# A change to a kernel

A Trainium2 kernel in raw Bass. Each change is traced through the code before it is run; then its result is given, and at the end why.

## The inputs

From the reference program:

~~~python
D_MODEL = 1024
BATCH = 1
SEQ = 256
DEPTH = 2
HEAD_DIM = 64
D_MIX = D_MODEL
POOL_WIDTH = D_MIX // 4
POOL_WINDOWS = (2, 4, 8, 16)
POOL_GROUP = POOL_WIDTH // len(POOL_WINDOWS)
MOBA_WIDTH = D_MIX // 4
MOBA_HEADS = MOBA_WIDTH // HEAD_DIM
MOBA_BLOCK = 256
MOBA_TOPK = 3
MOBA_QCHUNK = 32
DIL_WIDTH = D_MIX // 4
DIL_HEADS = DIL_WIDTH // HEAD_DIM
DILATIONS = ((128, 1), (512, 4), (2048, 16))
CONV_WIDTH = D_MIX - POOL_WIDTH - MOBA_WIDTH - DIL_WIDTH
CONV_KERNEL = 31
ROPE_THETA = 500000.0
ROPE_DIMS = HEAD_DIM // 4
D_FF = 2816
RMS_EPS = 1e-6
LN_EPS = 1e-5
NEG_INF = -1e30
OFF_POOL = 0
OFF_MOBA = OFF_POOL + POOL_WIDTH
OFF_DIL = OFF_MOBA + 3 * MOBA_WIDTH
OFF_CONV = OFF_DIL + 3 * DIL_WIDTH
D_IN = OFF_CONV + 2 * CONV_WIDTH
GRID_W = 64
CTX_LEN = 256
EPS = 1e-6
NEG_INF_2 = -1e30
MIX_WIDTH = D_MODEL
A_GROUPS = 4
A_CHUNK = 128
A_WIDTH = MIX_WIDTH // 2
A_GDIM = A_WIDTH // A_GROUPS
B_HEADS = 8
B_WIDTH = MIX_WIDTH - A_WIDTH
B_HDIM = B_WIDTH // B_HEADS
def setup_inputs(seed=0):
    out = dict(first_inputs(seed))
    for name, value in second_inputs(seed + 1).items():
        if name != "x":
            out[name + "_2"] = value
    return out
def setup_inputs(seed=0):
    import zlib
    import numpy as np
    out = dict(_drawn_inputs(seed))
    spreads = {}
    factors = {'conv_b': 6.396,
     'conv_ln_b': 8.0,
     'a_b_s_2': 3.235,
     'a_v_g_2': 5.624,
     'b_rpb_2': 6.343,
     'c_q_g_2': 8.0,
     'c_k_g_2': 8.0,
     'conv_b_2': 5.417}
    for name, (base, spread) in spreads.items():
        noise = np.random.default_rng([zlib.crc32(name.encode()), seed]).standard_normal(out[name].shape)
        drawn = base * np.exp(spread * noise) if base else spread * noise
        out[name] = __import__('jax').numpy.asarray(drawn.astype(out[name].dtype))
    for name, factor in factors.items():
        out[name] = (out[name] * factor).astype(out[name].dtype)
    return out
~~~

## The kernel

This version passes the check below. Parts that the changes do not touch are left out, as marked.

~~~python
from contextlib import ExitStack
import numpy as np
import concourse.bass as bass
from concourse import mybir
F = mybir.dt.float32
R = mybir.dt.float32r
I32 = mybir.dt.int32
ACT = mybir.ActivationFunctionType
ALU = mybir.AluOpType
AX = mybir.AxisListType.X
MUL, ADD, SUB = ALU.mult, ALU.add, ALU.subtract
DEPTH = 2
# ... lines 13 to 22 left out
    at, out = 0, {}
# ... lines 24 to 29 left out
        self.sem, self.step, self.count, self.at, self.known = sem, step, 0, {}, False
    def tick(self, key):
        self.count += self.step
        self.also(key)
        return self.sem, self.step
# ... lines 35 to 50 left out
def weight_order():
# ... lines 52 to 60 left out
    for l in range(DEPTH):
# ... lines 62 to 64 left out
        else:
            out += [("w_qkv", j) for j in (0, 1, 4, 2, 3, 5)]
            out += [("w_out_c", j) for j in range(4)]
# ... lines 68 to 71 left out
def program(nc, a, out):
    with ExitStack() as ctx:
        def sb(name, shape, dt=F):
            return ctx.enter_context(nc.sbuf_tensor("s_" + name, shape, dt))
        raw = sb("raw", [128, SLOTS, 2048])
        wh = sb("wh", [128, SLOTS, 2048], R)
        wl = sb("wl", [128, SLOTS, 2048], R)
        X = sb("X", [128, 2, 8, 256])
        xx = sb("xx", [128, 2, 8, 512], R)
        xh, xl = xx[:, 0, :, :], xx[:, 1, :, :]
        big = sb("big", [128, 11264])
        hh = sb("hh", [128, 2, 512], R)
        hl = sb("hl", [128, 2, 512], R)
        tmp = sb("tmp", [128, 6, 512])
        aux = sb("aux", [128, 2, 512])
        ropes = sb("ropes", [128, 2, 256])
        ca_at, ca_n = columns(C_ALL)
        c1_at, c1_n = columns(C_ONE)
        c2_at, c2_n = columns(C_TWO)
        v_at, v_n = columns(VECS)
        ca = sb("ca", [128, ca_n])
        cb = sb("cb", [128, max(c1_n, c2_n)])
        vec = sb("vec", [128, v_n])
        st = sb("st", [128, 8, 16])
# ... lines 96 to 101 stand in the diff
        ps = [ctx.enter_context(nc.psum_tensor(f"ps{i}", [128, 512], F)) for i in range(8)]
        gain_dram = nc.dram_tensor("gain_dram", [4, 16, 128], F).ap()
        signals = []
        def signal(name, step=1):
            signals.append(Signal(ctx.enter_context(nc.semaphore("s_" + name)), step))
            return signals[-1]
        vec_in, ca_in, pos_in = (signal(n, 16) for n in ("vec_in", "ca_in", "pos_in"))
        norm_in, x_in = signal("norm_in", 16), [signal(f"x_in{i}", 16) for i in range(2)]
        first_raw = [signal(f"first_raw{i}", 16) for i in range(2)]
        cb_in, ctx_in, out_done = (signal(n, 16) for n in ("cb_in", "ctx_in", "out_done"))
        raw_in = [signal(f"raw_in{i}", 16) for i in range(SLOTS)]
        ada_in = [signal(f"ada_in{i}", 16) for i in range(2)]
        bias_in = [signal(f"bias_in{i}", 16) for i in range(4)]
        gains_out, gains_copied = signal("gains_out", 16), signal("gains_copied")
        gain_in = {key: signal("gain_in_" + "".join(map(str, key)), 16) for key in
                   ("final", ("m", 0, 0), ("m", 0, 1), ("f", 0, 0), ("f", 0, 1), ("m", 1, 0))}
        product = signal("product")
        w_high, x_high, squared, rooted = (signal(n) for n in ("w_high", "x_high", "squared", "rooted"))
        gated, copied, exped, turned = (signal(n) for n in ("gated", "copied", "exped", "turned"))
        half, shifted, table = (signal(n) for n in ("half", "shifted", "table"))
        evened = signal("evened")
        w_low, x_low, summed, scaled = (signal(n) for n in ("w_low", "x_low", "summed", "scaled"))
        normed, hidden, resid, tapped = (signal(n) for n in ("normed", "hidden", "resid", "tapped"))
# ... lines 125 to 130 stand in the diff
        rows_in, rows_summed = signal("rows_in", 16), signal("rows_summed")
        multiplied, folded = signal("multiplied"), signal("folded")
        def const(name):
            i, n = ca_at[name]
            return ca[:, i:i + n]
        def one(name):
            i, n = c1_at[name]
            return cb[:, i:i + n]
# ... lines 139 to 146 left out
        def pair(ap):
            return ap.rearrange("p (a t) -> p a t", t=256)
        def both(t):
            return t.unsqueeze(1).to_broadcast([128, 2, 256])
        def T(i):
            return tmp[:, i, :]
# ... lines 153 to 156 left out
        order = weight_order()
        unit = {nj: u for u, nj in enumerate(order)}
        four = unit["ffn2_down", 11]
        place, taken_from, given_to, last, now = [], [], {}, {}, -1
        for u, (name, j) in enumerate(order):
            if u == unit["w_out_c", 3]:
                last[3] = unit["w_qkv", 5]
            p = min(range(4 if u < four and name != "w_out" or u >= unit["w_out_c", 3] else 3),
# ... lines 165 to 185 left out
        def out_both(k, lo):
            return xh[:, k, lo:lo + 256], xl[:, k, lo:lo + 256]
# ... lines 188 to 194 left out
        Ys = [by_token(big[:, 2048 * q:2048 * q + 2048]) for q in range(2)]
# ... lines 196 to 209 left out
        before = {("mix", 0): ("ffn1", 0), ("ffn2", 0): ("mix", 0), ("ffn1", 1): ("ffn2", 0), ("mix", 1): ("ffn1", 1),
                  ("ffn2", 1): ("mix", 1), ("final", 0, 0): ("ffn2", 1)}
        def gain(s, k):
            return v({"mix": "mix_norm"}.get(s[0], s[0] + "_norm"), 8 * s[1] + k)
        def ada_buf(f):
            return big[:, 5632 + 2048 * (f % 2):7680 + 2048 * (f % 2)]
        hc = big[:, 0:572].rearrange("p (c t) -> p c t", t=286)
        yc = big[:, 572:1084].rearrange("p (c t) -> p c t", t=256)
        qk = {n: big[:, 1084 + 512 * i:1596 + 512 * i] for i, n in enumerate(("qd", "kd", "qm", "km"))}
        vs = {n: big[:, 3132 + 512 * i:3644 + 512 * i].rearrange("p (a f) -> p a f", f=256)
              for i, n in enumerate(("vd", "vm"))}
        U = big[:, 9728:10272].rearrange("p (c t) -> p c t", t=272)
        W1 = big[:, 10272:10816].rearrange("p (c t) -> p c t", t=272)
        W2 = aux[:, :, :].rearrange("p a t -> p (a t)")[:, 0:544].rearrange("p (c t) -> p c t", t=272)
        cos1, sin1 = ropes[:, 0, :], ropes[:, 1, :]
        strips = big[:, 10816:11136]
        strip_c = strips[:, 22:278].rearrange("p (k n) -> p k n", k=8)
        def c_strip(k, i):
            return strips[:, 32 * k + 22 - 2 * i:32 * k + 54 - 2 * i]
        def ones_strip(v):
            return strips[:, 283 - v:315 - v]
        rows = X[:, 1, :, :]
# ... lines 232 to 237 stand in the diff
        Ke = big[:, 2048:4096].rearrange("p (c t) -> p c t", t=512)
        Ve = big[:, 4096:6144].rearrange("p (a f) -> p a f", f=512)
        Ue = big[:, 6144:8192].rearrange("p (c t) -> p c t", t=512)
        VA = big[:, 8192:10240].rearrange("p (a f) -> p a f", f=512)
        bias_at = [aux[:, 0, :], aux[:, 1, :], big[:, 10240:10752], big[:, 10752:11264]]
        Qo = big[:, 0:2048].rearrange("p (c t) -> p c t", t=256)
        Ko = big[:, 2048:3072].rearrange("p (c t) -> p c t", t=512)
        Vo = big[:, 3072:4096].rearrange("p (a f) -> p a f", f=256)
        k_places = [big[:, 10240:10752], big[:, 10752:11264], cb[:, 768:1280], cb[:, 1280:1792]]
# ... lines 247 to 340 left out
        def even_heads():
            heads = []
            for h in range(16):
                rb, c, ctx_ = 64 * (h % 2), h % 8 // 2, h // 8
                heads.append({
                    "keys": 256 if ctx_ else 512,
                    "mask": None if ctx_ else lambda q, h=h: pair(bias_at[h % 4])[:, q, :],
# ... lines 348 to 351 left out
                    "qk_in": [copied["even", "qk", 7, 1]], "v_in": [copied["even", "v", h % 8 // 4, 1]]})
            return Attention(
                "even", heads, [big[:, 8192 + 512 * i:8704 + 512 * i] for i in range(4)],
                [tmp[:, 2 * i:2 * i + 2, :].rearrange("p a t -> p (a t)") for i in range(2)],
                lambda p: out_both(4 + p % 4, 256 * (p // 4)), (0, 1, 2, 3), (4, 5), (6, 7))
        def odd_heads():
            heads = []
            for h in range(16):
                kv, rb, c = h // 4, 64 * (h % 2), h // 2
                heads.append({
                    "keys": 512, "mask": None,
                    "q": lambda q, rb=rb, c=c: Qo[rb:rb + 64, c, 128 * q:128 * q + 128],
                    "k": k_places[kv][rb:rb + 64, :],
# ... lines 365 to 371 stand in the diff
                [big[:, 8192 + 1024 * i:9216 + 1024 * i] for i in range(2)],
                lambda p: out_both(p, 0), (4, 5, 6, 7), (0, 1), (2, 3))
        def sync(sp):
            def load(*which):
                for name, j in which:
                    u = unit[name, j]
                    if u >= SLOTS:
                        sp.wait_ge(*w_low[u - SLOTS])
                    sp.dma_start(raw[:, u % SLOTS, :], a[name][j]).then_inc(*raw_in[u % SLOTS].tick(u))
            first, second = a[order[0][0]][order[0][1]], a[order[1][0]][order[1][1]]
            sp.dma_start(raw[:, 0, 0:1024], first[:, 0:1024]).then_inc(*first_raw[0].tick(0))
            sp.dma_start(X[:, 1, 0:4, :], a["x"][:, 0:4, :]).then_inc(*x_in[0].tick(0))
            sp.dma_start(X[:, 1, 4:8, :], a["x"][:, 4:8, :]).then_inc(*x_in[1].tick(0))
            sp.dma_start(raw[:, 0, 1024:2048], first[:, 1024:2048]).then_inc(*raw_in[0].tick(0))
            sp.dma_start(ca[:, :], a["c_all"]).then_inc(*ca_in.tick(0))
            sp.dma_start(raw[:, 1, 0:1024], second[:, 0:1024]).then_inc(*first_raw[1].tick(1))
            sp.dma_start(raw[:, 1, 1024:2048], second[:, 1024:2048]).then_inc(*raw_in[1].tick(1))
            load(*order[2:3])
            sp.dma_start(ropes[:, 0, :].bitcast(I32), a["pos"]).then_inc(*pos_in.tick(0))
            load(*order[3:4])
            load(*order[4:7])
            sp.dma_start(ada_buf(0), a["w_ada"][0]).then_inc(*ada_in[0].tick(0))
            load(*order[7:9])
            sp.dma_start(ada_buf(1), a["w_ada"][1]).then_inc(*ada_in[1].tick(1))
            load(*order[9:10])
            sp.dma_start(cb[:, 0:c1_n], a["c_one"]).then_inc(*cb_in.tick("one"))
            second = unit["ffn2_gate", 12] + 3
            load(*order[10:second])
            sp.wait_ge(*product[("mix", 1), "out", 3])
            sp.dma_start(cb[:, 0:c2_n], a["c_two"]).then_inc(*cb_in.tick("two"))
            sp.dma_start(X[:, 1, :, :], a["ctx"]).then_inc(*ctx_in.tick(0))
            wo = unit["w_out_ab", 0]
            load(*order[second:wo + 1])
            sp.wait_ge(*resid["pre", 0, 0, 3])
            for h in range(4):
                sp.dma_start(bias_at[h], a["bias"][h]).then_inc(*bias_in[h].tick(h))
            load(*order[wo + 1:wo + 3])
# ... lines 409 to 415 stand in the diff
            sp.wait_ge(*out_done[3])
        def tensor(pe):
            freed = {}
            def claim(b):
                if b in freed:
                    pe.wait_ge(*freed[b])
            def mm(o, lhsT, rhs, start, stop):
                return pe.matmul(o, lhsT, rhs, start=start, stop=stop, skip_group_check=True)
            def mm3(o, lh, ll, rh, rl, start, stop):
                mm(o, ll, rh, start, False)
                mm(o, lh, rl, False, False)
                return mm(o, lh, rh, False, stop)
            def idle_products(b, n, values):
                claim(b)
                for _ in range(n):
                    mm(ps[b][:, 0:256], values[:, 0:128], values, True, True)
            def x_cols(k, lo, n):
                return xh[:, k, lo:lo + n], xl[:, k, lo:lo + n]
            def w_cols(u, k, lo, n):
                return wide(wh, u)[:, k, lo:lo + n], wide(wl, u)[:, k, lo:lo + n]
            def chunks(u, banks, keys, N, x_waits=None, k_major=False, lo=0, aside={}, at=None, last=True):
                pe.wait_ge(*w_low[u])
                one_bank = len(banks) == 1
                for b in banks:
                    if at is None or at[1]:
                        claim(b)
                steps = [(k, c) for k in range(8) for c in range(2)] if k_major else \
                    [(k, c) for c in range(2) for k in range(8)]
                for n, (k, c) in enumerate(steps):
                    if n in aside:
                        aside[n]()
# ... lines 447 to 452 left out
                    m = mm3(ps[b][:, off:off + N], *w_cols(u, k, 128 * c, 128), *x_cols(k, lo, N), start, k == 7)
# ... lines 454 to 457 left out
            def halves(u, banks, key, x_waits=None, aside={}):
                pe.wait_ge(*w_low[("first half", u) if u < 2 else u])
                for b in banks:
                    claim(b)
                steps = [(k, c) for k in range(8) for c in range(2)] if x_waits or u == 1 else \
                    [(k, c) for c in range(2) for k in range(8)]
                for n, (k, c) in enumerate(steps):
# ... lines 465 to 471 left out
                    W, L = w_cols(u, k, 128 * c, 128)
# ... lines 473 to 477 left out
            def tokens(u, banks, keys, tiles, x_waits=None, together=False, aside={}, last=True, source=None):
# ... lines 479 to 484 left out
                for n, (k, i) in enumerate(steps):
# ... lines 486 to 494 left out
                    W, L = w_cols(u, k, 0, 256)
# ... lines 496 to 549 left out
            def spread(key, t, b, after):
                pe.wait_ge(*scaled[key, "diag"])
                claim(b)
                mm(ps[b][:, 0:256], const("mean256"), T(t)[:, 0:256], True, True).then_inc(*product.tick((key, "rs")))
# ... lines 554 to 580 left out
            def bound_turn(B, *ps_):
                for p in ps_:
                    b = turn_bank[B][p]
                    claim(b)
                    pe.wait_ge(*normed[norm_of(B), p // 2 * 2 + 1])
# ... lines 586 to 589 left out
                    m.then_inc(*product.tick((norm_of(B), "turn", p)))
                    freed[b] = x_low[norm_of(B), p]
            def ctx_tokens(i):
# ... lines 593 to 597 left out
                m.then_inc(*product.tick(("ctx tokens", i)))
                freed[b] = copied["ctx tokens", i]
            def turn(s, p):
                b = p
                prev = before[s]
                claim(b)
                pe.wait_ge(*resid[prev, p if prev[0] == "mix" else 2 * (p // 2) + 1])
                for t in range(2):
                    for c in range(2):
                        m = pe.transpose(ps[b][:, 256 * c + 128 * t:256 * c + 128 * t + 128],
                                         Xt[:, t, 256 * p + 128 * c:256 * p + 128 * c + 128], const("ident"))
                m.then_inc(*product.tick((s, "turn", p)))
                freed[b] = x_low[s, "x", 2 * p + 1]
# ... lines 611 to 680 left out
            def scores(H, p):
                for q in range(2):
                    for h, hd in H.pair_of(p):
# ... lines 684 to 687 left out
                        mm(H.score(h, q), hd["q"](q), hd["k"](hd["W"][q]), True, True).then_inc(
# ... lines 689 to 702 left out
            def values(H, p):
# ... lines 704 to 710 left out
                for kc in range(nkc):
                    for h, hd in H.pair_of(p):
                        lo = 128 if hd["W"][0] <= 128 * kc else 0
# ... lines 714 to 717 left out
            def unit_scores(A, u):
                for j, (q, off, n) in enumerate(A.parts(u)):
                    for i, hd in A.pair_of(u):
# ... lines 721 to 724 left out
                        mm(ps[A.bank(u, i)][:, off:off + n], hd["q"](q), hd["k"], True, True).then_inc(
# ... lines 726 to 754 left out
            def attend(A, n):
                if n < len(A.units):
                    unit_scores(A, n)
                if n >= 3:
                    unit_values(A, n - 3)
                if 2 <= n < len(A.units) + 2:
                    unit_turns(A, n - 2)
            def mixer(l):
# ... lines 763 to 765 left out
                def project(j, after, x_waits=None, aside={}):
                    b = at["in", j]
                    chunks(unit["w_in", 9 * l + j], [b], [(s, "in", j)], 256, x_waits, x_waits is not None, aside=aside)
                    freed[b] = after
                def rope(n, t):
# ... lines 771 to 773 left out
                    mm(ps[b][:, :], const("rope1"), T(t), True, True).then_inc(*product.tick((s, "rope", n)))
# ... lines 775 to 836 left out
            def out_proj(l, name, streams, x_waits, aside):
# ... lines 838 to 923 left out
            def turn_tile(t):
                B = ("m", 1, 0)
                for k in range(8):
                    if k % 2 == 0:
                        claim(4 + k // 2)
                        pe.wait_ge(*normed[norm_of(B), t + 2 * (k // 4)])
                    m = pe.transpose(turned_tile(t, k), Ys[0][:, t, 128 * k:128 * k + 128], const("ident"))
                    if k % 2:
                        m.then_inc(*product.tick((norm_of(B), "turn", t, k // 2)))
                        freed[4 + k // 2] = x_low[norm_of(B), t, k // 2]
            def out_tiles():
                B = ("m", 1, 0)
                for t in range(2):
                    for j in range(4):
                        u, bank = unit["w_out_c", j], 2 * t + j // 2
                        pe.wait_ge(*w_low[u])
                        if j % 2 == 0:
                            claim(bank)
                        for k in range(8):
# ... lines 943 to 947 left out
                            W, L = w_cols(u, k, 0, 256)
# ... lines 949 to 957 left out
            def odd():
# ... lines 959 to 970 left out
                def root(x, t, b, at):
                    pe.wait_ge(*squared["odd", x])
                    if at == 0:
                        claim(b)
                    for n in range(4):
                        m = mm(ps[b][:, at + 2 * n:at + 2 * n + 2], T(t)[:, 128 * n:128 * n + 128], const("headcols"),
                               True, True)
                    m.then_inc(*product.tick(("odd", "root", x)))
                    freed[b] = rooted["odd", x]
                def scale(x, t, b):
                    claim(b)
# ... lines 982 to 997 stand in the diff
                def step1():
                    scale("k0", 0, 5)
                    scale("k1", 1, 3)
# ... lines 1001 to 1023 stand in the diff
                out_tiles()
            C = ("pre", 0, 1)
            def gain_lines_():
                claim(4)
                pe.wait_ge(*modulated[0])
                pe.wait_ge(*modulated[1])
                for i, (l, c) in enumerate(((0, 16), (0, 40))):
                    pe.transpose(ps[4][0:16, 128 * i:128 * i + 128], mod[:, l, c:c + 8, :].rearrange("p k s -> p (k s)"),
                                 const("ident"))
                pe.transpose(ps[4][0:8, 256:384], mod[:, 1, 16:24, 0], const("ident"))
                pe.transpose(ps[4][0:8, 384:512], v("final_norm", 0, 8), const("ident")).then_inc(*product.tick("gain lines"))
# ... lines 1035 to 1041 left out
            idle_products(0, 8, big[:, 0:256])
            for l in range(DEPTH):
# ... lines 1044 to 1047 left out
                else:
                    ffn("ffn2", l, None, {2: lambda: (stat(C, 3, 5, summed[C]), gain_lines_()), 3: lambda: spread(C, 4, 6, normed[C, 3]),
# ... lines 1050 to 1058 left out
            for p in range(4):
                claim(4 + p)
                for t in range(2):
                    for c in range(2):
                        m = pe.transpose(ps[4 + p][:, 256 * c + 128 * t:256 * c + 128 * t + 128],
                                         Xs[0][:, t, 256 * p + 128 * c:256 * p + 128 * c + 128], const("ident"))
                m.then_inc(*product.tick(("out x", p)))
            for p in range(4):
                claim(p)
                pe.wait_ge(*normed["out", p // 2 * 2 + 1])
                for t in range(2):
                    for c in range(2):
                        m = pe.transpose(ps[p][:, 256 * c + 128 * t:256 * c + 128 * t + 128],
                                         Ys[0][:, t, 256 * p + 128 * c:256 * p + 128 * c + 128], const("ident"))
                m.then_inc(*product.tick(("out y", p)))
        def scalar(act):
# ... lines 1075 to 1088 left out
            def fill():
# ... lines 1090 to 1094 left out
                if f % 12 == 11:
# ... lines 1096 to 1098 left out
                    act.activation(tmp[:, 5, 0:256], ps[7][:, 256:512], ACT.Copy).then_inc(*half.tick(g))
# ... lines 1100 to 1103 left out
            def x_high_parts(s, p):
                for c in range(2):
                    act.wait_ge(*product[s, "turn", p])
# ... lines 1107 to 1163 left out
            def ffn(tag, l, aside={}, beside_down={}):
# ... lines 1165 to 1167 left out
                for j in range(11):
# ... lines 1169 to 1174 left out
                    act.wait_ge(*normed[s, "g", j])
# ... lines 1176 to 1205 left out
            def turned_out(H, p):
                for h, hd in H.pair_of(p):
                    for q in range(2):
# ... lines 1209 to 1211 left out
                        W = hd["W"][q]
# ... lines 1213 to 1228 left out
            def unit_turned(A, u):
                for i, hd in A.pair_of(u):
# ... lines 1231 to 1233 left out
                    src = ps[A.tbank[i]][:, :]
                    if A.units[u][1] is None:
                        src, dst = (src.rearrange("p (q c t) -> p q c t", q=2, t=128),
                                    A.pt(u, i).rearrange("p c (q t) -> p q c t", t=128))
                    else:
                        src, dst = src.rearrange("p (c t) -> p c t", t=128), A.pt(u, i)
                    act.activation(dst, src, ACT.Copy).then_inc(*turned.tick((A.name, u, i)))
            def attend(A, n, between=None):
                if 1 <= n <= len(A.units):
                    unit_exps(A, n - 1)
                if between:
                    between()
                if n >= 3 and A.ends(n - 3):
                    out_high(A, A.units[n - 3][0])
                if 2 <= n < len(A.units) + 2:
                    unit_turned(A, n - 2)
            def mixer(l):
# ... lines 1251 to 1255 left out
                def copy(j, n, t):
                    act.wait_ge(*product[s, "in", j])
                    act.activation(T(t), ps[at["in", j]][:, :], ACT.Copy).then_inc(*copied.tick((s, n)))
# ... lines 1259 to 1275 left out
                act.wait_ge(*roped[s, "qd"])
# ... lines 1277 to 1281 left out
                act.wait_ge(*roped[s, "kd"])
# ... lines 1283 to 1333 left out
            def spread_norm(key, s, tiles, b, mods, parts=range(4)):
                for p in parts:
                    t = T(tiles[p])
                    for n in range(2):
                        A, B = mods(2 * p + n, s)
                        act.wait_ge(*normed[key, p])
# ... lines 1340 to 1348 left out
            def ctx_squares():
# ... lines 1350 to 1355 left out
                for b in range(4):
                    if b == 3:
                        act.wait_ge(*summed[C, 1])
                    act.activation(pair(T((3, 4, 5, 4)[b])), stream(b, 1), ACT.Square).then_inc(*squared.tick((C, b)))
# ... lines 1360 to 1363 left out
            def ctx_tokens(i):
                act.wait_ge(*product["ctx tokens", 2 if i < 2 else 3])
# ... lines 1366 to 1407 left out
            def bound_high(B, mods, *ps_):
                q = B[2]
                for p in ps_:
                    for c in range(2):
                        A, S = mods(2 * p + c, q)
                        act.wait_ge(*product[norm_of(B), "turn", p])
# ... lines 1414 to 1416 left out
            def even():
# ... lines 1418 to 1429 left out
                for j in (2, 3):
                    for n in range(2):
                        act.wait_ge(*product["even", "va", j, n])
                        act.activation(VA[:, 2 * n:2 * n + 2, 256 * (j - 2):256 * (j - 2) + 256],
                                       pair(ps[{0: 4, 1: 0}[n] + j - 2][:, :]), ACT.Gelu_apprx_tanh).then_inc(
# ... lines 1435 to 1496 left out
            def conv_ffn(l, streams, aside, chain):
# ... lines 1498 to 1520 left out
                for j in range(11):
# ... lines 1522 to 1539 left out
                    if j in aside:
                        gains(aside[j], y_out[("m", 0, 1), 3])
# ... lines 1542 to 1550 left out
            def odd():
# ... lines 1552 to 1564 left out
                def square(x, t, b, ready):
                    act.wait_ge(*product[ready])
                    if x == "q3":
                        act.wait_ge(*roped["odd", "k"])
                    act.activation(T(t), ps[b][:, :], ACT.Square).then_inc(*squared.tick(("odd", x)))
                def root(x, n, at):
                    act.wait_ge(*product["odd", "root", {"k0": "k1", "q0": "q1"}.get(x, x)])
                    act.activation(hcol[:, 16 * n:16 * n + 8], ps[{"q3": 1}.get(x, 2)][:, at:at + 8], ACT.Sqrt,
                                   bias=v("eps6")).then_inc(*rooted.tick(("odd", x)))
                def copy(x, t, b, gain, key):
                    act.wait_ge(*product["odd", "scale" if x[0] == "k" else "root", {"q0": "q1"}.get(x, x)])
                    act.activation(T(t), ps[b][:, :], ACT.Copy, scale=v(gain)).then_inc(*copied.tick(key))
                square("k0", 0, 6, ("odd", "k", 0))
                square("k1", 1, 7, ("odd", "k", 1))
                root("k0", 0, 0)
                root("k1", 1, 8)
                square("q0", 2, 0, ("odd", "q", 0))
                square("q1", 3, 1, ("odd", "q", 1))
                copy("k0", 0, 6, "k_g", ("odd", "k raw", 0))
                copy("k1", 1, 7, "k_g", ("odd", "k raw", 1))
# ... lines 1585 to 1597 stand in the diff
                    act.wait_ge(*copied["odd", "k ctx", 1])
                    act.activation(k_places[kv][0:64, :], Ko[64 * (kv % 2):64 * (kv % 2) + 64, kv // 2, :],
                                   ACT.Copy).then_inc(*copied.tick(("odd", "k", kv)))
                square("q3", 0, 5, ("odd", "q", 3))
                high_after(u[3])
                copy("q2", 4, 4, "q_g", ("odd", "q", 2))
                root("q3", 2, 0)
                copy("q3", 0, 5, "q_g", ("odd", "q", 3))
                attend(H, 0)
                attend(H, 1)
                for n in range(2):
                    act.wait_ge(*product["odd", "v", n])
                    act.activation(Vo[:, 2 * n:2 * n + 2, :], pair(ps[2 + n][:, :]), ACT.Copy).then_inc(
                        *copied.tick(("odd", "v", n)))
                gains(("m", 1, 0), y_out[("f", 0, 0), 3])
                for n in range(2, len(H.units) + 3):
                    attend(H, n)
# ... lines 1615 to 1633 left out
                def tile_high(t):
                    for k in range(8):
                        A, S = pre_ffn(1)(k, 0)
                        act.wait_ge(*product[norm_of(B), "turn", t, k // 2])
# ... lines 1638 to 1644 left out
                high_after(unit["w_out_c", 0])
# ... lines 1646 to 1657 left out
            def sines(which):
                act.wait_ge(*angle["sin", which])
                act.activation(ropes[:, which, :], aux[:, 0, 256:512], ACT.Sin).then_inc(*copied.tick(("sin", which)))
# ... lines 1661 to 1694 left out
            for p in range(4):
                act.wait_ge(*product["out x", p])
                act.activation(X[:, 1, 2 * p:2 * p + 2, :], pair(ps[4 + p][:, :]), ACT.Copy).then_inc(
                    *copied.tick(("out x", p)))
        def vector(dve):
# ... lines 1700 to 1716 left out
                    dve.tensor_scalar(t[:, 128 * t_:128 * t_ + 128], const("ident"), R_[:, 2 + t_:3 + t_], 256.0, MUL,
                                      MUL).then_inc(*scaled.tick((key, "diag")))
# ... lines 1719 to 1737 left out
                    dve.tensor_scalar(T(4)[:, 128 * t:128 * t + 128], const("ident"), Rc[:, t:t + 1], 256.0, MUL,
                                      MUL).then_inc(*scaled.tick((s, "diag")))
# ... lines 1740 to 1774 left out
            def hid_low(s, n, hid, j, q):
                dve.wait_ge(*x_high[s, "h", n])
                dve.tensor_tensor(pair(hl[:, n % 2, :]), hid[:, 2 * j:2 * j + 2, 256 * q:256 * q + 256],
                                  f32(pair(hh[:, n % 2, :])), SUB).then_inc(*x_low.tick((s, "h", n)))
# ... lines 1779 to 1783 left out
            def ffn(tag, l, aside={}, beside_down={}):
                s = (tag, l)
                hid = big[:, 0:NF * 256].rearrange("p (c t) -> p c t", t=256)
                for j in range(11):
# ... lines 1788 to 1798 left out
                    dve.tensor_tensor(pair(T(j % 2)), pair(T(j % 2)), both(Rb), MUL).then_inc(*normed.tick((s, "g", j)))
# ... lines 1800 to 1803 left out
                    dve.tensor_tensor(hid[:, 2 * j:2 * j + 2, :], pair(T(j % 2)), pair(T(2 + j % 2)), MUL).then_inc(
# ... lines 1805 to 1828 left out
            def remainders(which):
                C1, C2 = 6.28125, 1015 / 2.0 ** 19
                C3 = float(np.float32(2 * np.pi - C1 - C2))
                if not which:
                    dve.wait_ge(*copied["sin", 1])
# ... lines 1834 to 1838 left out
                angles_done(dve.tensor_scalar(rr, rr, 3.1415925, -3.1415925, ALU.min, ALU.max), ("sin", which))
            def rope_pair(x, m, t, b, dst, cos, sin, t2, final):
                dve.wait_ge(*product[m])
                dve.tensor_tensor(pair(t2), pair(ps[b][:, :]), both(sin), MUL).then_inc(*roped.tick((*x, "sin")))
                dve.tensor_tensor(pair(dst), pair(t), both(cos), MUL).then_inc(*roped.tick((*x, "cos")))
                dve.wait_ge(*roped[(*x, "cos")])
                dve.tensor_tensor(dst, dst, t2, ADD).then_inc(*roped.tick(final))
            def masks(H, p):
                for h, hd in H.pair_of(p):
# ... lines 1848 to 1862 left out
                    for q in range(2):
                        c = cols(2 * h + q)
                        if hd["mask"]:
                            dve.wait_ge(*masked[H.name, h, q])
                            src = H.e(h, q, hd["W"][q])
                        else:
                            dve.wait_ge(*product[H.name, "s", h, q if H.banks2(h) else 1])
                            src = H.score(h, q)
                        dve.tensor_reduce(c[:, 0:1], src, AX, ALU.max, negate=True).then_inc(
# ... lines 1872 to 1887 left out
            def unit_maxima(A, u):
                for i, hd in A.pair_of(u):
# ... lines 1890 to 1900 left out
                    dve.tensor_reduce(A.stat(u, "max", i, 0, n), S[:, :].rearrange("p (j w) -> p j w", j=n) if n > 1 else
                                      S[:, :], AX, ALU.max, negate=True).then_inc(
# ... lines 1903 to 1921 left out
            def attend(A, n):
                if 2 <= n < len(A.units) + 2:
                    unit_divide(A, n - 2)
                if n < len(A.units):
                    unit_maxima(A, n)
                if n >= 3 and A.ends(n - 3):
                    out_low(A, A.units[n - 3][0])
            def mixer(l):
# ... lines 1930 to 1934 left out
                dve.tensor_tensor(hc[:, :, 30:286], pair(ps[at["in", 7]][:, :]), both(Rb), MUL).then_inc(
# ... lines 1936 to 1938 left out
                dve.tensor_tensor(pair(T(4)), pair(ps[at["in", 8]][:, :]), both(Rb), MUL).then_inc(*mixed.tick((s, "g")))
                dve.wait_ge(*copied["sin", 0])
                dve.tensor_tensor(cosR, cos1, Rb, MUL).then_inc(*mixed.tick((s, "cos")))
                dve.tensor_tensor(sinR, sin1, Rb, MUL).then_inc(*mixed.tick((s, "sin")))
# ... lines 1943 to 1946 left out
                dve.tensor_tensor(U[:, :, 16:272], pair(ps[at["in", 0]][:, :]), both(Rb), MUL).then_inc(
# ... lines 1948 to 1950 left out
                dve.tensor_tensor(hc[:, :, 30:286], hc[:, :, 30:286], pair(T(4)), MUL).then_inc(*mixed.tick((s, "h")))
                low_after(unit["w_in", 9 * l])
                taps = [(k, c) for k in range(31) for c in range(2)]
                def conv(n):
                    for k, c in taps[:n]:
                        wk = v("conv_w", 62 * l + 2 * k + c)
                        src = hc[:, c, k:k + 256]
# ... lines 1958 to 1967 left out
                def rope(n, t):
                    dve.wait_ge(*(roped[s, {"kd": "qd", "qm": "kd", "km": "qm"}[n]] if n != "qd" else mixed[s, "sin"]))
# ... lines 1970 to 2073 left out
            def modulation(l):
# ... lines 2075 to 2079 left out
                for n, (c, f) in enumerate(((1, 0), (2, 1), (4, 2), (5, 3))):
                    src = mod[:, l, 8 * c:8 * c + 8, :]
# ... lines 2082 to 2091 left out
            def spread_norm(key, s, tiles, b, parts=range(4)):
                for p in parts:
# ... lines 2094 to 2096 left out
                    dve.tensor_tensor(pair(T(tiles[p])), stream(p, s), both(ps[b][:, 0:256]), MUL).then_inc(
# ... lines 2098 to 2123 left out
            def bound_sum(B, n):
# ... lines 2125 to 2129 left out
                dve.tensor_reduce(bound(q, ("sum", n)), m, AX, ADD).then_inc(*summed.tick((B, n)))
# ... lines 2131 to 2143 left out
            def bound_norm(B):
# ... lines 2145 to 2147 left out
                for b in range(4):
                    dve.wait_ge(*resid[(*B, b)])
                    dve.tensor_scalar(half_of(Ys[q], b), half_of(Xs[q], b), bound(q, ("over", 1))[:, b % 2:b % 2 + 1],
                                      None, MUL).then_inc(*normed.tick((norm_of(B), b)))
# ... lines 2152 to 2170 left out
            def even():
# ... lines 2172 to 2190 left out
                for t in range(4):
                    src, c = VA[:, t, :], cols(t)
                    for j in (2, 3):
                        dve.wait_ge(*gated["even", "va", j, t // 2])
                    dve.bn_stats(c[:, 0:6], src).then_inc(*centred.tick(("even", "stats", t)))
# ... lines 2196 to 2200 left out
                    dve.tensor_scalar(src, src, c[:, 6:7], c[:, 1:2], SUB, MUL).then_inc(*centred.tick(("even", "y", t)))
                    dve.wait_ge(*centred["even", "y", t])
                    dve.tensor_tensor(src, src, two("a_v_g"), MUL).then_inc(*centred.tick(("even", t)))
# ... lines 2204 to 2248 left out
            def conv_ffn(l, streams, chain):
# ... lines 2250 to 2271 left out
                def multiply(j):
                    for c in range(ns):
                        dst = (hid[:, 2 * j + c:2 * j + c + 1, :] if ns == 2 else hid[:, 2 * j:2 * j + 2, :])
# ... lines 2275 to 2304 left out
            def odd():
# ... lines 2306 to 2319 left out
                cos2, sin2 = two("cos2"), two("sin2")
# ... lines 2321 to 2325 left out
                def root(x, t, n):
                    c = hcol[:, 16 * n:16 * n + 16]
                    dve.wait_ge(*rooted["odd", x])
                    dve.reciprocal(c[:, 8:16], c[:, 0:8]).then_inc(*scaled.tick(("odd", x, "r")))
                    dve.wait_ge(*scaled["odd", x, "r"])
                    dve.tensor_scalar(T(t).rearrange("p (n f) -> p n f", f=64),
                                      c[:, 8:16].unsqueeze(2).to_broadcast([128, 8, 64]), 0.125 if x[0] == "k" else 1.0,
                                      None, MUL).then_inc(*scaled.tick(("odd", x)))
# ... lines 2334 to 2351 stand in the diff
                root("k1", 1, 1)
                scale("k0", 0, 5, ("odd", "k raw", 0))
                scale("k1", 1, 3, ("odd", "k raw", 1))
                q_root("q0", 2)
                q_root("q1", 0)
                low_after(u[4])
                turn_k(0)
# ... lines 2359 to 2375 stand in the diff
                    attend(H, n)
                low_after(u[5])
                B = ("m", 1, 0)
                def tile_evict(t, h):
                    b = t + 2 * h
                    dve.wait_ge(*squared[B, "y", b])
                    dve.wait_ge(*gain_in[B][0])
                    dve.tensor_tensor(half_of(Ys[0], b), ps[2 * t + h][:, :], gain_rows[B][h], MUL).then_inc(
                        *y_out.tick((B, b)))
                def tile_sum(t, n):
                    dve.wait_ge(*squared[B, "yx"[n], t + 2])
                    dve.tensor_reduce(tile_bound(("sum", n), t), tile_bound("yx"[n], t), AX, ADD).then_inc(
# ... lines 2388 to 2399 left out
                def tile_norm(t):
                    tile_sum(t, 1)
                    tile_over(t, 1)
                    for b in (t, t + 2):
                        dve.wait_ge(*resid[(*B, b)])
                        dve.tensor_scalar(half_of(Ys[0], b), half_of(Xs[0], b), tile_bound(("over", 1), t), None,
                                          MUL).then_inc(*normed.tick((norm_of(B), b)))
# ... lines 2407 to 2428 left out
                low_after(unit["w_out_c", 0])
                tile_evict(1, 0)
                tile_low(0)
                tile_sum(1, 0)
                tile_evict(1, 1)
                tile_resid(1)
                tile_norm(1)
                tile_low(1)
                low_after(unit["w_out_c", 1])
# ... lines 2438 to 2443 stand in the diff
            enter(("mix", 0))
            mixer(0)
            ffn("ffn2", 0)
            enter(("ffn1", 1))
            ffn("ffn1", 1)
            enter(("mix", 1))
            mixer(1)
            ffn("ffn2", 1, {10: lambda: modulation(0)}, {0: lambda: modulation(1), 1: ctx_sums, 2: ctx_root} | {
# ... lines 2452 to 2477 left out
            for b in range(4):
                dve.wait_ge(*y_out[O, b])
                dve.tensor_scalar(half_of(Ys[0], b), half_of(Ys[0], b), bound(0, ("over", 0))[:, b % 2:b % 2 + 1], None,
                                  MUL).then_inc(*normed.tick(("out", b)))
# ... lines 2482 to 2488 left out
        def gpsimd(pool):
            pool.memset(big[:, 0:256], 0.0).then_inc(*cleared.tick("idle"))
# ... lines 2491 to 2531 left out
            for h in range(8):
# ... lines 2533 to 2536 left out
                pool.tensor_tensor(t, t, both(two("near")), ADD).then_inc(*biased.tick(h))
# ... lines 2538 to 2552 left out
def _constants():
    def swap(half, size):
        m = np.zeros((128, 128), np.float32)
        for o in range(128):
            d = o % 64
            if d < half:
                m[o + half, o] = -1.0
            elif d < size:
                m[o - half, o] = 1.0
        return m
# ... lines 2563 to 2592 left out
    return c_all.astype(np.float32), [m.astype(np.float32) for m in c_one], [m.astype(np.float32) for m in c_two]
def _layout(i):
# ... lines 2595 to 2615 left out
    const = np.broadcast_to(np.array([[1e-6, 1e-5]], np.float32), (128, 2))
# ... lines 2617 to 2624 left out
    key = np.arange(256)[None, None, :]
# ... lines 2626 to 2657 left out
~~~

## The check

Each version is built for the chip and then run in the instruction-level simulator with its race detector on. The run must end, and the outputs must be finite and agree with the reference within bounds. A version can fail by a data race, a semaphore race, a deadlock, NaN or inf, wrong values, a read of memory that it has not written, or a refusal by the build. The simulator fills memory that was never written with NaN and refuses most reads of bytes that still belong to an earlier tile. The race detector takes semaphore waits and drains, with what follows from them, as order. Queue order serves between TensorE's matmuls and transposes, except in the row-tile case below; on another engine it does not order a compute instruction's write after an earlier compute instruction's read, whatever the distance. It also counts as data races, when nothing orders them, two engines on one PSUM bank and 32-partition quadrant, reads included; two matmuls from different row tiles of one tiling mode into one bank and quadrant; and two Pool instructions in which different Q7 cores both read or both write the same 16 partitions, the cores being counted from each operand's start partition. A wait on an engine's compute instruction covers its earlier compute instructions. Most reads of SBUF or PSUM bytes last written under another tensor's name are refused, padding included.

## Change 1, to the kernel above

~~~diff
--- before.py
+++ after.py
@@ -96,6 +96,7 @@
         mod = sb("mod", [128, 2, 48, 2])
         pick = sb("pick", [128, 24])
         tiny = sb("tiny", [128, 1])
+        turn_sign = sb("turn_sign", [128, 1])
         rcol = sb("rcol", [128, 8])
         hcol = sb("hcol", [128, 48])
         bcol = sb("bcol", [128, 2, 24])
@@ -125,6 +126,8 @@
         added, picked = signal("added"), signal("picked")
         roped, masked, row_max, divided = (signal(n) for n in ("roped", "masked", "row_max", "divided"))
         raw_max = signal("raw_max")
+        k_swapped, q_swapped = signal("k_swapped", 16), [signal(f"q_swapped{j}", 16) for j in range(4)]
+        k_twice, signed = signal("k_twice", 16), signal("signed")
         modulated, angle, centred, mixed = (signal(n) for n in ("modulated", "angle", "centred", "mixed"))
         y_out, shifted_low = (signal(n) for n in ("y_out", "shifted_low"))
         biased, cleared = (signal(n) for n in ("biased", "cleared"))
@@ -232,6 +235,8 @@
         def row_sum(f):
             return big[:, 9728 + 256 * (f % 4):9984 + 256 * (f % 4)]
         q_over = ropes[:, 0, 0:32]
+        def swapped(j):
+            return big[:, 8192 + 512 * j:8704 + 512 * j]
         def ln_col(t):
             return bcol[:, t, 0:16]
         Qe = big[:, 0:2048].rearrange("p (c t) -> p c t", t=512)
@@ -365,7 +370,7 @@
                     "v": lambda kc, kv=kv: Vo[:, kc, 64 * kv:64 * kv + 64],
                     "over": lambda q, n=1, h=h, c=c: q_over[:, 4 * c + 2 * q + h % 2:4 * c + 2 * q + h % 2 + n],
                     "over_in": scaled["odd", f"q{c // 2}", "r"],
-                    "qk_in": [roped["odd", "q", c // 2], copied["odd", "k", 3], mixed["odd", "k", 3]],
+                    "qk_in": [roped["odd", "q", c // 2], copied["odd", "k", 3], k_twice["odd", "k", 3]],
                     "v_in": [copied["odd", "v", 1]]})
             return Attention(
                 "odd", heads, [big[:, 4096 + 512 * i:4608 + 512 * i] for i in range(4)],
@@ -409,7 +414,29 @@
             for h in range(4, 8):
                 sp.wait_ge(*masked["even", h // 2 * 2 - 3, h % 2])
                 sp.dma_start(bias_at[h % 4], a["bias"][h]).then_inc(*bias_in[h % 4].tick(h))
-            load(*order[wo + 3:])
+            after = unit["w_out_c", 2]
+            load(*order[wo + 3:after])
+            def swap(dst, src, done, key):
+                for at in range(0, 128, 32):
+                    to = at + 32 - 64 * (at // 32 % 2)
+                    sp.dma_start(dst[to:to + 32], src[at:at + 32]).then_inc(*done.tick(key))
+            for n in range(2):
+                sp.wait_ge(*normed["odd", f"k{n}"])
+            swap(pair(T(5)), tmp[:, 0:2, 0:256], k_swapped, "k")
+            for j in range(2):
+                sp.wait_ge(*copied["odd", "q", j])
+                swap(swapped(j), T(2 + j), q_swapped[j], j)
+            load(*order[after:after + 1])
+            for kv in range(4):
+                sp.wait_ge(*roped["odd", "k"])
+                sp.wait_ge(*copied["odd", "k ctx", 1])
+                sp.dma_start(k_places[kv][64:128, :], Ko[64 * (kv % 2):64 * (kv % 2) + 64, kv // 2, :]).then_inc(
+                    *k_twice.tick(("odd", "k", kv)))
+            load(*order[after + 1:after + 2])
+            for j in range(2, 4):
+                sp.wait_ge(*copied["odd", "q", j])
+                swap(swapped(j), T((4, 0)[j - 2]), q_swapped[j], j)
+            load(*order[after + 2:])
             for p in range(4):
                 sp.wait_ge(*resid["out", p])
                 sp.dma_start(out[:, 2 * p:2 * p + 2, :], X[:, 1, 2 * p:2 * p + 2, :]).then_inc(*out_done.tick(p))
@@ -982,16 +1009,9 @@
                     pe.wait_ge(*scaled["odd", x])
                     for n in range(4):
                         at = slice(128 * n, 128 * n + 128)
-                        m = mm(ps[b][:, at], T(t)[:, at], const("ident"), True, True)
+                        m = pe.transpose(ps[b][:, at], T(t)[:, at], const("ident"))
                     m.then_inc(*product.tick(("odd", "scale", x)))
                     freed[b] = normed["odd", x]
-                def turn(x, t, b, lo, n):
-                    if lo == 0:
-                        claim(b)
-                    pe.wait_ge(*(normed["odd", x] if x[0] == "k" else copied["odd", "q", int(x[1])]))
-                    mm(ps[b][:, lo:lo + n], const("rope2"), T(t)[:, 0:n], True, True).then_inc(
-                        *product.tick(("odd", "turn", x)))
-                    freed[b] = roped["odd", x, "sin"]
                 def step0():
                     root("k0", 0, 2, 0)
                     root("k1", 1, 2, 8)
@@ -1001,23 +1021,15 @@
                     root("q0", 2, 2, 0)
                     root("q1", 3, 2, 8)
                 def step2():
-                    turn("k0", 0, 6, 0, 256)
-                    turn("k1", 1, 6, 256, 256)
                     root("q2", 4, 2, 0)
                 def step3():
-                    turn("q0", 2, 6, 0, 512)
-                    turn("q1", 3, 7, 0, 512)
                     root("q3", 0, 1, 0)
-                def step4():
-                    turn("q2", 4, 6, 0, 512)
-                def step5():
-                    turn("q3", 0, 7, 0, 512)
                 chunks(u[2], [4], [("odd", "q", 2)], 256, aside={3: step0, 11: step1})
                 freed[4] = copied["odd", "q", 2]
                 chunks(u[3], [5], [("odd", "q", 3)], 256, aside={3: step2})
                 freed[5] = copied["odd", "q", 3]
                 tokens(u[5], [2, 3], [("odd", "v", 0), ("odd", "v", 1)], (0, 1, 2, 3),
-                       aside={1: step3, 9: step4, 17: step5, 23: lambda: attend(H, 0), 25: lambda: attend(H, 1)})
+                       aside={1: step3, 23: lambda: attend(H, 0), 25: lambda: attend(H, 1)})
                 freed[2], freed[3] = copied["odd", "v", 0], copied["odd", "v", 1]
                 for n in range(2, len(H.units) + 3):
                     attend(H, n)
@@ -1585,13 +1597,13 @@
                 high_after(u[4])
                 root("q0", 2, 0)
                 root("q1", 0, 8)
+                copy("q0", 2, 0, "q_g", ("odd", "q", 0))
+                copy("q1", 3, 1, "q_g", ("odd", "q", 1))
                 square("q2", 4, 4, ("odd", "q", 2))
                 high_after(u[2])
                 for n in range(2):
                     act.wait_ge(*normed["odd", f"k{n}"])
                     act.activation(Ko[:, n, 256:512], T(n)[:, 256:512], ACT.Copy).then_inc(*copied.tick(("odd", "k ctx", n)))
-                copy("q0", 2, 0, "q_g", ("odd", "q", 0))
-                copy("q1", 3, 1, "q_g", ("odd", "q", 1))
                 root("q2", 1, 0)
                 for kv in range(4):
                     act.wait_ge(*roped["odd", "k"])
@@ -2334,18 +2346,23 @@
                 def scale(x, t, b, key):
                     dve.wait_ge(*copied[key])
                     dve.tensor_tensor(T(t), T(t), ps[b][:, :], MUL).then_inc(*normed.tick(("odd", x)))
-                def turn_q(j, t, b):
-                    x = ("odd", f"q{j}")
+                def turn_q(j, t):
+                    x, dst, turned_by = ("odd", f"q{j}"), big[:, 512 * j:512 * j + 512], swapped(j)
                     dve.wait_ge(*copied["odd", "q", j])
-                    dve.wait_ge(*roped[("odd", "q", j - 2) if j >= 2 else ("odd", "k")])
-                    rope_pair(x, ("odd", "turn", f"q{j}"), T(t), b, big[:, 512 * j:512 * j + 512], cos2, sin2,
-                              T((5, 1)[j % 2]), ("odd", "q", j))
+                    dve.tensor_tensor(pair(dst), pair(T(t)), both(cos2), MUL).then_inc(*roped.tick((*x, "cos")))
+                    dve.wait_ge(*q_swapped[j][j])
+                    dve.scalar_tensor_tensor(out=pair(turned_by), in0=pair(turned_by), scalar=turn_sign[:, 0:1],
+                                             in1=both(sin2), op0=MUL, op1=MUL).then_inc(*roped.tick((*x, "sin")))
+                    dve.wait_ge(*roped[(*x, "sin")])
+                    dve.tensor_tensor(dst, dst, turned_by, ADD).then_inc(*roped.tick(("odd", "q", j)))
                 def turn_k(n):
                     x, at = f"k{n}", slice(256 * n, 256 * n + 256)
-                    dve.wait_ge(*product["odd", "turn", "k1"])
-                    dve.tensor_tensor(T(5)[:, at], ps[6][:, at], sin2, MUL).then_inc(*roped.tick(("odd", x, "sin")))
                     dve.tensor_tensor(Ko[:, n, 0:256], T(n)[:, 0:256], cos2, MUL).then_inc(*roped.tick(("odd", x, "cos")))
-                    dve.wait_ge(*roped["odd", x, "cos"])
+                    dve.wait_ge(*k_swapped["k"])
+                    dve.wait_ge(*signed[0])
+                    dve.scalar_tensor_tensor(out=T(5)[:, at], in0=T(5)[:, at], scalar=turn_sign[:, 0:1], in1=sin2,
+                                             op0=MUL, op1=MUL).then_inc(*roped.tick(("odd", x, "sin")))
+                    dve.wait_ge(*roped["odd", x, "sin"])
                     dve.tensor_tensor(Ko[:, n, 0:256], Ko[:, n, 0:256], T(5)[:, at], ADD).then_inc(
                         *roped.tick(("odd", "k")))
                 root("k0", 0, 0)
@@ -2359,17 +2376,12 @@
                 turn_k(1)
                 q_root("q2", 1)
                 low_after(u[2])
-                for kv in range(4):
-                    dve.wait_ge(*roped["odd", "k"])
-                    dve.wait_ge(*copied["odd", "k ctx", 1])
-                    dve.tensor_copy(k_places[kv][64:128, :], Ko[64 * (kv % 2):64 * (kv % 2) + 64, kv // 2, :]).then_inc(
-                        *mixed.tick(("odd", "k", kv)))
-                turn_q(0, 2, 6)
-                turn_q(1, 3, 7)
+                turn_q(0, 2)
+                turn_q(1, 3)
                 q_root("q3", 2)
                 low_after(u[3])
-                turn_q(2, 4, 6)
-                turn_q(3, 0, 7)
+                turn_q(2, 4)
+                turn_q(3, 0)
                 attend(H, 0)
                 attend(H, 1)
                 for n in range(2, len(H.units) + 3):
@@ -2438,6 +2450,7 @@
                 low_after(unit["w_out_c", 2])
                 low_after(unit["w_out_c", 3])
             enter_first(("ffn1", 0))
+            dve.tensor_reduce(turn_sign[:, :], const("rope2"), AX, ADD, negate=True).then_inc(*signed.tick(0))
             dve.tensor_reduce(pick[:, :], const("ident").rearrange("p (g j) -> p j g", g=4)[:, 0:24, :], AX, ADD).then_inc(
                 *picked.tick(0))
             ffn("ffn1", 0, {2: lambda: (angles(), whole_turns(0.0)), 3: lambda: remainders(1), 5: lambda: whole_turns(0.25), 6: lambda: remainders(0)})
~~~

### Trace

1. The hunks in diff order.
- H1 adds the SBUF tensor `turn_sign` [128,1].
- H2 adds the semaphores `k_swapped`, `q_swapped[0..3]` and `k_twice` (step 16) and `signed` (step 1).
- H3 adds `swapped(j)` = big[8192+512j : 8704+512j], so j=0..3 covers 8192..10240.
- H4 makes odd attention wait for `k_twice["odd","k",3]` instead of `mixed`.
- H5 splits the SP load tail. It inserts swap DMAs into T(5) and swapped(j), and four DMAs into k_places[kv][64:128].
- H6 turns PE `scale` into a transpose and removes the rope2 products in banks 6 and 7.
- H7 moves the ACT copies of q0 and q1 ahead of square q2.
- H8 rewrites `turn_q` and `turn_k` on DVE.
- H9 removes the DVE k_places copies and changes the arguments of the `turn_q` calls.
- H10 adds one DVE reduction of rope2 into `turn_sign`.

2. Swap indices. For `at`=0,32,64,96, `to = at + 32 - 64*(at//32 % 2)` gives 32, 0, 96, 64. Each 64-row head exchanges its halves. `swap(half, size)` puts -1 at row o+half for d<half and +1 at row o-half for half <= d < size. With half 32, a row sum is +1 for d<32 and -1 above; `negate=True` gives -1 and +1, the output signs wanted. Whether rope2 is built with half 32 is left out, so values rest on that. For k, source and destination slices are both [32,2,256], and T(5) receives k0 in columns 0..255 and k1 in 256..511. The shapes agree.

3. Semaphore counts. Each `swap` ticks four times by 16. The key keeps the last count if `also` overwrites, so the waits are at 64. Four DMAs share one semaphore; can a partial count satisfy the wait? The Trainium skill's DMA page warns about shared semaphores below the full total. Here 64 is the full total of `k_swapped`, of each `q_swapped[j]`, and of `k_twice` at kv=3. No intermediate value is waited on.

4. PE scale. `mm(..., T(t)[:, at], ident)` computed T.T @ I, and `pe.transpose(ps, T, ident)` gives the same. Both sides are fp32 and 128 square, and the same form stands elsewhere with `const("ident")`. It is legal.

5. Removed PE turns. Banks 6 and 7 held raw k0 and k1, read by ACT `copy("k0", 0, 6, ...)` and `copy("k1", 1, 7, ...)`. The removed turns called `claim`, then moved `freed[6]` and `freed[7]`. The k chunk's own freed values are in omitted lines. The old `claim(6)` before turn k0 relied on them, and nothing printed uses these banks again before attention.

6. SP queue, looking for a cycle. SP waits for normed k0 and k1, which need PE step1 and the raw copies, none of which needs a swap. It then waits for copied q0 and q1. ACT now issues those right after root q1, before the square of q2 and before its wait on `normed`. DVE `turn_k(0)` waits for `k_swapped`, whose DMAs need only normed k. The k_places DMAs follow `roped["odd","k"]` and `copied["odd","k ctx",1]`; ACT reaches the latter without `k_twice`. Next, `load(w_out_c 3)` waits for an earlier w_low that DVE produces without attention. The q2 and q3 copies need root products that come before `attend(H, 0)` in `aside`. No cycle shows.

7. Reuse of T buffers. ACT `square("q3", 0, 5, ...)` overwrites T(0), which the k swap reads. Is it held? It waits for `roped["odd", "k"]`, whose last tick follows `dve.wait_ge(*k_swapped["k"])`. Closed. T(2) and T(3), read by the q swaps, are kept until DVE passes `q_swapped[j][j]`. The moved ACT copies overwrite T(2) and T(3) after `product["odd","root","q1"]`, so the PE reads are over.

8. swapped(j) against P buffers. Odd attention places its turned probabilities at big[8192+1024i], the same 2048 columns. ACT writes them only after PE turns unit 0, which needs DVE's divide. That divide stands behind `turn_q(3, 0)` in DVE order, and a wait on it covers DVE's earlier instructions. Closed. Earlier users such as VA and the even buffers precede the q projection through x_low. Other owners in omitted lines cannot be followed.

9. k_places by DMA. Bias reads at big 10240..11264 belong to even attention and precede `roped["odd","k"]`. ACT's write of [0:64] carries the same two waits. Rows 64..127 are disjoint from it, and H4 makes PE wait for all four DMAs. Ko is complete: 0:256 by roped, 256:512 by the ctx copies.

10. `turn_q` on DVE. The cos product waits for `copied["odd","q",j]`. The scalar_tensor_tensor waits for the swap, with a [128,1] fp32 scalar and SBUF operands starting at partition 0. The add waits for `roped[(*x, "sin")]`, a later DVE instruction than cos, so both operands are covered. Legal and ordered. `signed[0]` was already waited for in `turn_k`.

11. `turn_k` on DVE. The first instruction is now `dve.tensor_tensor(Ko[:, n, 0:256], T(n)[:, 0:256], cos2, MUL)`. T(0) and T(1) were written by DVE itself: `dve.tensor_tensor(T(t), T(t), ps[b][:, :], MUL).then_inc(*normed.tick(("odd", x)))`. The old body began with `dve.wait_ge(*product["odd", "turn", "k1"])`, and PE turn k1 had waited for `normed["odd","k1"]`. That round trip went with the removed block. The waits on `k_swapped["k"]` and `signed[0]` come after the cos product. For n=0, is anything left in front?

12. DVE order there is: scale k0, scale k1, `q_root("q0", 2)`, `q_root("q1", 0)`, `low_after(u[4])`, `turn_k(0)`.
- q_root should wait for rooted q0 and q1. ACT issues these after `product["odd","root","q1"]`.
- PE issues that product in step1 after `scale`, which waited for `scaled["odd", x]`, an instruction before the normed ones. `claim(2)` leads to rooted k1. Bank 5's `freed[5] = normed["odd", "k0"]` is claimed only by the q3 chunk, later.
- `low_after(u[4])` should depend on a w_high that ACT issues before its own `normed` wait.

None of these reaches normed k0. The bodies of q_root and low_after are left out. A wait inside them on a DVE tick of their own would cover the scale, but q_over's contiguous layout, 8j + 2n + h%2, lets q_root be a single reciprocal without one.

13. Does queue order serve? The Trainium skill's VectorE page warns that the DRAIN does not make a same-engine read-after-write safe and asks for a semaphore. Between compute instructions, the check excuses queue order only on TensorE. So the write of T(0)[0:256] and the read in `turn_k(0)` are unordered. For n=1 the earlier `k_swapped` wait inside `turn_k(0)` implies normed k1, so only k0 is exposed.

14. Weighing. The count, deadlock, bank and overwrite suspicions close on the printed lines. The H10 reduction sits beside `pick`, which reads the same `ca` tensor, and its result is waited for. The standing fault is the lost normed wait before the first cos product of k. It is static, so it would be reported on any schedule unless an omitted helper contains a covering wait. The forecast is a data race on T(0) within DVE. The main doubts are the unseen q_root and low_after.

Verdict before the run: it fails with a data race (chance of passing: 42 in 100).

### Result

The version failed with a data race.

~~~text
RaceCondition: Single-core race (core 0)
READ(s_tmp) without proper synchronization with prior op WRITE(s_tmp) which is DVE instruction #1342, but this READ is only synchronized with DVE instructions through #1341.
Prior Instruction I-18526 : DVE TensorTensor wait:S[s_copied]>=45 out=[dt.float32@s_tmp_set:[[3072, 128], [1, 512]]] in=[dt.float32@s_tmp_set:[[3072, 128], [1, 512]], dt.float32@ps5_set:[[512, 128], [1, 512]]] op=AluOpType.mult  update:S[s_normed]++1
Current Instruction I-18535 : DVE TensorTensor out=[dt.float32@s_big_set+2048:[[11264, 128], [1, 256]]] in=[dt.float32@s_tmp_set:[[3072, 128], [1, 256]], dt.float32@s_cb_set:[[2304, 128], [1, 256]]] op=AluOpType.mult  update:S[s_roped]++1
~~~

## Trying a fix

Steps 11 to 13 found it. I-18526, DVE #1342, is `scale("k0", 0, 5, ...)`, reading ps5 and writing T(0) of s_tmp. I-18535 is the cos2 product of `turn_k(0)`, ordered only through #1341. The wait on `normed` must stand before that read.

~~~diff
--- before.py
+++ after.py
@@ -2358,4 +2358,5 @@
                 def turn_k(n):
                     x, at = f"k{n}", slice(256 * n, 256 * n + 256)
+                    dve.wait_ge(*normed["odd", x])
                     dve.tensor_tensor(Ko[:, n, 0:256], T(n)[:, 0:256], cos2, MUL).then_inc(*roped.tick(("odd", x, "cos")))
                     dve.wait_ge(*k_swapped["k"])
~~~

The wait names the tick of the very write that the message reports, so both k tiles are ordered before their cos products. The tick is issued earlier in the DVE stream and needs nothing from `turn_k`, so no new cycle arises and no count changes. The remaining risk is a second fault behind the first: an owner of `swapped(j)` or T(5) in left-out lines, or wrong values if rope2 is not built with half 32. Chance of passing: 82 in 100.

The patched version passed the check.

The run confirms the missing wait and shows no second fault in the simulator; the patched version was not run on a chip. It cures the fault and gives up no part of the change. "must stand before that read" is too narrow: moving up the `k_swapped` wait would order it too. "the very write that the message reports" holds for n=0; for n=1 the wait names k1's write, already covered through `k_swapped` in `turn_k(0)`.

## Why change 1 failed

The deciding rule comes from the check: between compute instructions, queue order serves only for TensorE's matmuls and transposes, the row-tile case excepted, so DVE's read of T(0) needs a wait or a drain that covers DVE's own write.

Before the change, `dve.wait_ge(*product["odd", "turn", "k1"])` gave that order, since the PE turns had waited for normed k0 and k1.

For the chip, the Trainium skill's VectorE page says that the DRAIN does not make same-engine read-after-write safe, but that one intervening DVE op removed the staleness measured. `scale("k1", 1, 3, ("odd", "k raw", 1))` intervenes, so likely only the checker objects; not run.

The trace in hindsight. The forecast of a data race on T(0) was right. Steps 11 to 13 decided it and hold, "only k0 is exposed" included. Step 13's use of the VectorE page left out the effect of an intervening DVE op.

Step 2 rested on rope2's left-out construction, step 5 on unseen freed values, and step 12 on the bodies of `q_root` and `low_after`. The failing run settles that neither helper waits as far as the k0 scale. Since the patched version passes with one added wait, the deadlock, semaphore and value doubts are settled for the simulator.

To carry over. When a detour through another engine is replaced, list the waits deleted with it and check whether one also ordered the engine's own earlier write. A new wait placed after the first read of that data does not replace it.
